# A change to a kernel

A Trainium2 kernel in Tile. Each change is traced through the code before it is run; then its result is given, and at the end why.

## The inputs

From the reference program:

~~~python
D_MODEL = 1024
BATCH = 1
SEQ = 256
DEPTH = 2
N_MIXERS = 2
N_CONV_LAYERS = (DEPTH + 1) // 2
N_MLA_LAYERS = DEPTH // 2
N_DENSE_LAYERS = (DEPTH + 1) // 2
N_MOE_LAYERS = DEPTH // 2
CONV_WIDTH = 3
N_HEADS = 8
QK_NOPE_DIM = 128
QK_ROPE_DIM = 64
QK_HEAD_DIM = QK_NOPE_DIM + QK_ROPE_DIM
V_HEAD_DIM = 128
Q_LORA_RANK = 384
KV_LORA_RANK = 256
ROPE_THETA = 10000.0
Q_BLOCK = 128
D_FF_DENSE = 2816
N_EXPERTS = 8
TOP_K = 2
D_FF_EXPERT = 2048
EPS = 1e-6
DEPTH_2 = 1
HEAD_DIM = 64
A_Q_HEADS = 8
A_KV_HEADS = 2
A_GROUP = A_Q_HEADS // A_KV_HEADS
B_HEADS = 4
B_V_DIM = 2 * HEAD_DIM
A_Q = A_Q_HEADS * HEAD_DIM
A_KV = A_KV_HEADS * HEAD_DIM
B_QK = B_HEADS * 2 * HEAD_DIM
B_V = B_HEADS * B_V_DIM
MIX_WIDTH = A_Q + B_V
IN_WIDTH = A_Q + 2 * A_KV + 2 * B_QK + B_V
D_FF = 4 * D_MODEL
GRID_W = 64
REL_BUCKETS = 32
REL_MAX_DIST = 128
_drawn_inputs = setup_inputs
def setup_inputs(seed=0):
    out = dict(first_inputs(seed))
    for name, value in second_inputs(seed + 1).items():
        if name != "x":
            out[name + "_2"] = value
    return out
def setup_inputs(seed=0):
    import zlib
    import numpy as np
    out = dict(_drawn_inputs(seed))
    spreads = {}
    factors = {'mla_q_a_norm': 8.0,
     'mla_kv_a_norm': 5.695,
     'mla_q_norm': 8.0,
     'mla_k_norm': 7.214,
     'a_q_norm_g_2': 8.0,
     'a_k_norm_g_2': 8.0,
     'b_k_norm_g_2': 10.461,
     'lambda_q1_2': 8.717,
     'lambda_k2_2': 24.414,
     'b_q_norm_g_2': 2.696,
     'b_subln_g_2': 5.709,
     'mlp_norm_g_2': 2.717}
    for name, (base, spread) in spreads.items():
        noise = np.random.default_rng([zlib.crc32(name.encode()), seed]).standard_normal(out[name].shape)
        drawn = base * np.exp(spread * noise) if base else spread * noise
        out[name] = __import__('jax').numpy.asarray(drawn.astype(out[name].dtype))
    for name, factor in factors.items():
        out[name] = (out[name] * factor).astype(out[name].dtype)
    return out
~~~

## The kernel

This version passes the check below. Parts that the changes do not touch are left out, as marked.

~~~python
import math
from contextlib import ExitStack, contextmanager
import numpy as np
import concourse.bass as bass
import concourse.tile as tile
from concourse import mybir
from concourse._compat import with_exitstack
F32 = mybir.dt.float32
F32R = mybir.dt.float32r
BF16 = mybir.dt.bfloat16
I32 = mybir.dt.int32
AF = mybir.ActivationFunctionType
OP = mybir.AluOpType
AX = mybir.AxisListType
P = 128
T = 256
D = 1024
KD = D // P
EPS = 1e-6
NEG = float(np.finfo(np.float32).min)
H, NOPE, ROPE, QK, DV = 8, 128, 64, 192, 128
QL, KL = 384, 256
FF = 2816
E, FE = 8, 2048
FF2 = 4096
LAMBDA_INIT = 0.8 - 0.6 * math.exp(-0.3 * 0)
RAW_BUFS = 7
UNIT_BUFS = 5
AHEAD = 1
MORE_BUFS = 3
IN_ORDER = (512, 0, 768, 1280, 256, 1024, 1536, 1792, 2048)
OUT_AT = (10, 12, 13)
OUT_ORDER = (0, 512, 256, 768)
@with_exitstack
def block_kernel(ctx: ExitStack, tc: tile.TileContext, i, out):
    nc = tc.nc
    const = ctx.enter_context(tc.tile_pool(name="const", bufs=1))
    small = ctx.enter_context(tc.tile_pool(name="small", bufs=2))
    raws = ctx.enter_context(tc.tile_pool(name="raws", bufs=RAW_BUFS))
    units = ctx.enter_context(tc.tile_pool(name="units", bufs=UNIT_BUFS))
    acts = ctx.enter_context(tc.tile_pool(name="acts", bufs=2))
    hts = ctx.enter_context(tc.tile_pool(name="hts", bufs=1))
    psum = ctx.enter_context(tc.tile_pool(name="psum", bufs=8, space=bass.MemoryType.PSUM))
    dram = ctx.enter_context(tc.tile_pool(name="dram", bufs=1, space=bass.MemoryType.DRAM))
    def bank(name="bank"):
        return psum.tile([P, 512], F32, tag="b", name=name)
    def mm(o, lhsT, rhs, start, stop):
        return nc.tensor.matmul(o, lhsT, rhs, start=start, stop=stop)
    def blocks(n, width=P):
        return [slice(k * width, (k + 1) * width) for k in range(n)]
    x = const.tile([P, 2, D], F32, name="x")
    for ns in blocks(2, 512):
        nc.sync.dma_start(x[:, 0, ns], i["x"][0, :P, ns])
    def row_bcast(pool, src, n, name, queue=nc.scalar, **kw):
        t = pool.tile([P, n], F32, name=name, **kw)
        queue.dma_start(t, bass.AP(tensor=src.tensor, offset=src.offset, ap=[[0, P], [1, n]]))
        return t
    gain_rows = iter([i["norm_mix"][0], i["norm_ffn"][0], i["norm_mix"][1], i["norm_ffn"][1],
                      i["attn_norm_g_2"][0], i["mlp_norm_g_2"][0]])
    def next_gain(queue=nc.scalar):
        src = next(gain_rows, None)
        return None if src is None else row_bcast(acts, src, D, "gain", queue, bufs=1)
    gain = []
    first_gain = next(gain_rows)
    for ns in blocks(2, 512):
        nc.sync.dma_start(x[:, 1, ns], i["x"][0, P:, ns])
    @contextmanager
    def behind(*instructions):
        with ExitStack() as stack:
            for ins in instructions:
                stack.enter_context(tc.issue_after(ins.ins))
            yield
    fence, halves = [], []
    more, turn = [], [0]
    def load(src, a, b):
        pool = raws
        if more:
            pool = more[0] if turn[0] % (RAW_BUFS + MORE_BUFS) >= RAW_BUFS else raws
            turn[0] += 1
        t = pool.tile([P, 2048], F32, tag="raw", name="raw")
        v = t[:, : a * b].rearrange("p (a b) -> p a b", a=a)
        nc.sync.dma_start(v, src.rearrange("(a p) b -> p a b", p=P))
        return v
    def split(v):
        a, b = v.shape[1], v.shape[2]
        hi = units.tile([P, 1024], F32R, tag="hi", name="w_hi")
        lo = units.tile([P, 1024], F32R, tag="lo", name="w_lo")
        hv = hi[:, : a * b].rearrange("p (a b) -> p a b", a=a)
        lv = lo[:, : a * b].rearrange("p (a b) -> p a b", a=a)
        with behind(*fence):
            halves[:] = [nc.scalar.copy(hv, v),
                         nc.vector.tensor_tensor(lv, v, hv.bitcast(F32), op=OP.subtract)]
        return hv, lv
    def rows_of(w, order=None):
        for c in order or range(0, w.shape[0], 256):
            v = load(w[c : c + 256, :], 2, D)
            for k in range(2):
                yield split(v[:, k : k + 1])
    def columns_of(w):
        for c in range(0, w.shape[1], 256):
            v = load(w[:, c : c + 256], KD, 256)
            for fs in blocks(2):
                yield split(v[:, :, fs])
    def chunks(n):
        wide = n // 512
        cuts = [512] * (wide - 1) + [n % 512] * (n % 512 > 0) + [512]
        return [slice(sum(cuts[:k]), sum(cuts[: k + 1])) for k in range(len(cuts))]
    def chunk_of(w, cs):
        width = cs.stop - cs.start
        for rs in blocks(width // 256, D * 256 // width):
            v = load(w[rs, cs], 2048 // width, width)
            for k in blocks(2, 1024 // width):
                yield split(v[:, k])
    def up_and_down(ups, w_down, part=chunk_of):
        lower = rows_of(w_down)
        behind = 0
        for cs in chunks(w_down.shape[0]):
            for u in ups:
                yield from part(u, cs)
            for _ in range(behind):
                yield next(lower)
            behind = (cs.stop - cs.start) // P
        yield from lower
# ... lines 124 to 126 left out
        for _ in range(0, KD, 2):
# ... lines 128 to 169 left out
    def get():
        while len(ready) <= AHEAD:
            ready.append(next(stream, None))
        return ready.pop(0)
    def prepare(n):
        while len(ready) < n:
            ready.append(next(stream))
    def hilo(hi, lo, src, scale=None):
        if scale is None:
            nc.scalar.copy(hi, src)
            nc.vector.tensor_tensor(lo, src, hi.bitcast(F32), op=OP.subtract)
        else:
            nc.scalar.activation(hi, src, AF.Copy, scale=scale)
            nc.vector.scalar_tensor_tensor(lo, src, scale, hi.bitcast(F32), op0=OP.mult, op1=OP.subtract)
    def mm3(o, a_hi, a_lo, w_hi, w_lo, start, stop):
        mm(o, a_hi, w_hi, start, False)
        mm(o, a_lo, w_hi, False, False)
        mm(o, a_hi, w_lo, False, stop)
    def proj_T(h, fresh=False):
        o = bank().rearrange("p (f t) -> p f t", f=2)
        for f in range(2):
            hi, lo = get()
            late, early = ((hi, h[1]), (lo, h[0])) if fresh and f == 0 else ((lo, h[0]), (hi, h[1]))
            for k in range(KD):
                mm(o[:, f], hi[:, k], h[0][:, k], k == 0, False)
            for k in range(KD):
                mm(o[:, f], early[0][:, k], early[1][:, k], False, False)
            for k in range(KD):
                mm(o[:, f], late[0][:, k], late[1][:, k], False, k == KD - 1)
        return o
    def proj(h, width, fresh=None, midway=None):
        n = 1024 // width
        banks = [bank()[:, :width] for _ in range(2)]
# ... lines 203 to 211 left out
        for k0 in range(0, KD, n):
# ... lines 213 to 220 left out
    def new_acc():
        return [[bank("acc") for _ in range(2)] for _ in range(2)]
    def down(acc, parts, first=False, last=0, done=None, midway=None):
        def one(t, n, a, k, w, start, stop):
            ts, ns = slice(t * P, (t + 1) * P), slice(n * 512, (n + 1) * 512)
            mm3(acc[t][n], a[0][:, k, ts], a[1][:, k, ts], w[0][:, 0, ns], w[1][:, 0, ns], start, stop)
# ... lines 227 to 242 left out
    ident = const.tile([P, P], F32, name="ident")
# ... lines 244 to 246 left out
    mhalf = const.tile([P, 32], F32, name="mhalf")
    nc.vector.memset(mhalf, -0.5)
    warm = const.tile([P, 1], F32, name="warm")
    nc.scalar.activation(warm, mhalf[:, 0:1], AF.Square)
    cols = const.tile([P, 64], F32, name="cols")
    col_of = {}
    def turn_rows(rows, r, n):
        b = bank()
        nc.tensor.transpose(b[:, :n], rows, ident[:n, :n])
        nc.vector.tensor_copy(cols[:, r : r + n], b[:, :n])
    def columns(pool):
        rows = pool.tile([5, P], F32, name="rows")
        r = 0
        for name, src, n in (
            ("gq", i["mla_q_norm"][0][0:NOPE], 1), ("gk", i["mla_k_norm"][0][0:NOPE], 1),
            ("sub", i["b_subln_g_2"][0], 1), ("bq", i["b_q_norm_g_2"][0], 1), ("bk", i["b_k_norm_g_2"][0], 1),
        ):
# ... lines 264 to 275 left out
    def col(name):
        r0, n = col_of[name]
        return cols[:, r0 : r0 + n]
    def power(ms, m):
        rs = small.tile([P, 32], F32, name="rs")
        nc.gpsimd.tensor_tensor(rs[:, :m], ms, mhalf[:, :m], op=OP.pow)
        return rs[:, :m]
    def h_pair(name="hT"):
        t = hts.tile([P, KD, 2, T], F32R, tag="hT", name=name)
        return t[:, :, 0], t[:, :, 1]
    def first_norm(g):
        hi, lo = h_pair()
        xn = acts.tile([P, 2, D], F32, tag="xn", name="xn", bufs=1)
        factors = []
        for t in range(2):
            ss = small.tile([P, 2], F32, name="ss")
            for n, ns in enumerate(blocks(2, 512)):
                nc.scalar.activation(xn[:, t, ns], x[:, t, ns], AF.Square, accum_out=ss[:, n : n + 1])
            ms = small.tile([P, 1], F32, name="ms")
# ... lines 295 to 298 left out
        for t, ts in enumerate(blocks(2)):
# ... lines 300 to 312 left out
        return hi, lo
    def turned_in(hi, lo, src, k0, n):
        v = bank()[:, : n * P].rearrange("p (k t) -> p k t", k=n)
        for k, ks in enumerate(blocks(n)):
            nc.tensor.transpose(v[:, k], src[:, ks], ident)
        copy = nc.scalar.copy(hi[:, k0 : k0 + n], v)
        return lambda: (copy, nc.vector.tensor_tensor(lo[:, k0 : k0 + n], v, hi[:, k0 : k0 + n].bitcast(F32),
                                                      op=OP.subtract))
    class Entry:
        def __init__(self):
            self.both = hts.tile([P, KD, 2, T], F32R, tag="hT", name="hT")
            self.h = self.both[:, :, 0], self.both[:, :, 1]
            self.xg = acts.tile([P, 2, D], F32, tag="xn", name="xg", bufs=1)
            self.ss, self.ms, self.rs = (small.tile([P, 2], F32, name=n) for n in ("ss", "ms2", "rs2"))
        def half(self, t, acc=None):
            if t:
                self.second = acc
            else:
                self.enter(0, acc)
        def finish(self):
            self.enter(1, self.second)
            gain[0] = next_gain()
        def enter(self, t, acc):
            g, ts = gain[0], blocks(2)[t]
            left = []
            for n, ns in enumerate(blocks(2, 512)):
                if acc is not None:
                    nc.vector.tensor_tensor(x[:, t, ns], x[:, t, ns], acc[n], op=OP.add)
                nc.vector.tensor_tensor(self.xg[:, t, ns], x[:, t, ns], g[:, ns], op=OP.mult)
                left.append(turned_in(*(v[:, :, ts] for v in self.h), self.xg[:, t, ns], 4 * n, 4))
            for rest in left:
                fence[:] = rest()
            junk = acts.tile([P, D], BF16, tag="sg", name="junk")
            nc.scalar.activation(junk, x[:, t], AF.Square, accum_out=self.ss[:, t : t + 1])
            ms = self.ms[:, t : t + 1]
            nc.vector.tensor_scalar(ms, self.ss[:, t : t + 1], 1.0 / D, EPS, op0=OP.mult, op1=OP.add)
            nc.gpsimd.tensor_tensor(self.rs[:, t : t + 1], ms, mhalf[:, :1], op=OP.pow)
    mla_const = ExitStack()
    latent = mla_const.enter_context(tc.tile_pool(name="latent", bufs=1))
    mla_tab = latent.tile([P, 2, 4, 64], F32, name="mla_tab")
    axial_tab = const.tile([P, 2, 4, 64], F32, name="axial_tab")
    causal = latent.tile([P, 384], F32, name="causal")
    low_gain = latent.tile([P, QL + KL], F32, name="low_gain")
    lam = const.tile([P, 2], F32, name="lam")
    nlam = const.tile([P, 1], F32, name="nlam")
    wide_d = dram.tile([P, 4, 512], F32, name="wide_d")
    def mla_tables(pool):
        invf = row_bcast(pool, i["c_invf"], 32, "invf")
        posi = pool.tile([P, 2], I32, name="posi")
# ... lines 362 to 369 left out
        posf = pool.tile([P, 2], F32, name="posf")
        nc.vector.tensor_copy(posf, posi)
        angles = pool.tile([P, 2, 2, 32], F32, name="angles")
# ... lines 373 to 375 left out
        turns = pool.tile([P, 2, 32], F32, name="turns")
        whole = pool.tile([P, 2, 32], I32, name="whole")
# ... lines 378 to 385 left out
        over = pool.tile([P, 2, 32], F32, name="over")
# ... lines 387 to 395 left out
        sines = pool.tile([P, 2, 2, 32], F32, name="sines")
        nc.scalar.activation(sines, angles, AF.Sin)
        sin, cos = sines[:, 0], sines[:, 1]
        nsin = pool.tile([P, 2, 32], F32, name="nsin")
# ... lines 400 to 409 left out
    def axial_tables(pool):
        axcs = pool.tile([P, 2, 2, 64], F32, name="axcs")
# ... lines 412 to 423 left out
    def bias_rows(pool):
        rb = pool.tile([32, 4], F32, name="rb")
        nc.scalar.dma_start(rb, i["rel_bias_2"])
        onehot = pool.tile([32, 512], F32, name="onehot")
        nc.scalar.dma_start(onehot, i["c_bucket"])
        yield
        wide = pool.tile([4, 512], F32, name="wide")
        b = bank()
        mm(b[:4], rb, onehot, True, True)
        nc.vector.tensor_copy(wide, b[:4])
        nc.scalar.dma_start(wide_d.rearrange("p h c -> h p c"), wide[:, None, :].to_broadcast([4, P, 512]))
    def lambda_sums(pool):
        lams = [row_bcast(pool, i[f"lambda_{n}_2"][0], 64, f"lam_{n}") for n in ("q1", "k1", "q2", "k2")]
        yield
        lj = pool.tile([P, 64], F32, name="lj")
        for s in range(2):
            nc.vector.scalar_tensor_tensor(lj, lams[2 * s], 1.0, lams[2 * s + 1], op0=OP.mult, op1=OP.mult,
                                           accum_out=lam[:, s : s + 1])
    def negated_lambda():
        nc.scalar.activation(lam, lam, AF.Exp)
        nc.vector.tensor_tensor(nlam, lam[:, 1:2], lam[:, 0:1], op=OP.subtract)
        nc.vector.tensor_scalar(nlam, nlam, -LAMBDA_INIT, None, op0=OP.add)
    wr_hi, wr_lo = (const.tile([P, KD, E], F32R, name=f"wr_{s}") for s in ("hi", "lo"))
    def router_parts(pool):
        wr = pool.tile([P, KD, E], F32, name="wr")
        nc.scalar.dma_start(wr, i["moe_router"][0].rearrange("(k p) e -> p k e", p=P))
        yield
        hilo(wr_hi, wr_lo, wr)
    with tc.tile_pool(name="conv", bufs=2) as cp:
        row = cp.tile([1, D], F32, name="row", bufs=1)
        nc.scalar.dma_start(row, bass.AP(tensor=first_gain.tensor, offset=first_gain.offset, ap=[[D, 1], [1, D]]))
        rows = cp.tile([24, P], F32, name="rows", bufs=1)
        nc.scalar.dma_start(rows, i["conv_w"][0].rearrange("k (r p) -> (k r) p", p=P))
        one = cp.tile([1, P], F32, name="one", bufs=1)
        nc.vector.memset(one, 1.0)
        g = [bank() for _ in range(2)]
        for b, ns in zip(g, blocks(2, 512)):
# ... lines 461 to 464 left out
        y = [cp.tile([P, KD, T], F32R, name=f"y_{s}", bufs=1) for s in ("hi", "lo")]
        for f0 in range(0, KD, 2):
            pc = proj_T(h, f0 == 0)
            c_sb = cp.tile([P, 2, T], F32, name="c_sb")
# ... lines 469 to 473 left out
            v = cp.tile([P, 2, T + 2], F32, name="v")
            nc.vector.memset(v[:, :, 0:2], 0.0)
            nc.vector.tensor_tensor(v[:, :, 2:], c_sb, pu, op=OP.mult)
            cv = cp.tile([P, 2, T], F32, name="cv")
# ... lines 478 to 484 left out
            yv = cp.tile([P, 2, T], F32, name="yv")
# ... lines 486 to 488 left out
        entry = Entry()
        down(acc, [(y, k) for k in range(KD)], True, 4, entry.half)
    def ffn(n_ff, make, done):
        acc, waiting, turn = None, [], None
        sizes = [cs.stop - cs.start for cs in chunks(n_ff)]
        parts = lambda made, size: [(made, k) for k in range(size // P)]
        for n, size in enumerate(sizes):
            first_turn = turn
            turn = make(size, n == 0, (lambda: waiting.append(first_turn())) if n == 1 else None)
            if n:
                acc = acc or new_acc()
                down(acc, parts(waiting.pop(0), sizes[n - 1]), n == 1, midway=lambda: waiting.append(turn()))
        down(acc, parts(waiting.pop(0), size), False, 4, done)
    def new_parts(pool, shape):
        return [pool.tile(shape, F32R, name=f"a_{s}") for s in ("hi", "lo")]
    def token_major(pool, made, width):
        n = width // P
        a = [v[:, :n] for v in new_parts(pool, [P, 4, T])]
        for t, ts in enumerate(blocks(2)):
            turned_in(a[0][:, :, ts], a[1][:, :, ts], made[t], 0, n)()
        return a
    h, rs = entry.h, entry.rs
    with tc.tile_pool(name="parts0", bufs=2) as parts, tc.tile_pool(name="tables", bufs=1) as tp:
# ... lines 512 to 514 left out
        def gated(width, first, midway):
            pg = proj(h, width, entry.finish if first else None, midway)
            sg = [acts.tile([P, 512], F32, tag="sg", name="sg")[:, :width] for _ in range(2)]
# ... lines 518 to 528 left out
        def leave(t, acc):
            if t == 0:
                later.append(Entry())
            later[0].half(t, acc)
        ffn(FF, gated, leave)
    entry = later[0]
    h, ms, rs = entry.h, entry.ms, entry.rs
    with tc.tile_pool(name="mla", bufs=1) as mp, tc.tile_pool(name="heads", bufs=2) as hp:
        acc = new_acc()
        cut = ((0, QL), (QL, KL + ROPE))
        for k0 in range(0, KD, 4):
# ... lines 540 to 548 left out
        room = acts.tile([P, 2, D], F32, tag="xn", name="room", bufs=1)
        kr, junk = (room[:, :, c : c + ROPE] for c in (640, 704))
        low = [mp.tile([P, 5, T], F32R, name=f"low_{s}") for s in ("hi", "lo")]
        cqT, ckvT = ([v[:, c] for v in low] for c in (slice(0, 3), slice(3, 5)))
        for t, ts in enumerate(blocks(2)):
# ... lines 554 to 559 left out
        ss = mp.tile([P, 4], F32, name="ss4")
        low_ms = mp.tile([P, 2, 2], F32, name="low_ms")
        low_junk = acts.tile([P, D], BF16, tag="sg", name="junk")
# ... lines 563 to 565 left out
        eps_ms = mp.tile([P, 2], F32, name="eps_ms")
# ... lines 567 to 570 left out
        rkv = mp.tile([P, 2], F32, name="rkv")
        nc.gpsimd.tensor_tensor(rkv, low_ms[:, 1], mhalf[:, :2], op=OP.pow)
        krs = mp.tile([P, 2], F32, name="krs")
        nc.vector.tensor_tensor(krs, low_ms[:, 1], rkv, op=OP.mult)
        nc.vector.tensor_tensor(krs, krs, rs, op=OP.mult)
        ssr = mp.tile([P, 2], F32, name="ssr")
# ... lines 577 to 581 left out
        nc.vector.tensor_scalar(low_ms[:, 0], low_ms[:, 0], QK * EPS, None, op0=OP.mult)
        def rotate(dst, src, tab, n, tmp):
            a, b = (v[:, None, :].to_broadcast([P, n, 64]) for v in tab)
            nc.vector.tensor_tensor(tmp, src, a, op=OP.mult)
            nc.vector.tensor_tensor(dst[:, :, 0:32], src[:, :, 32:64], b[:, :, 0:32], op=OP.mult)
            nc.vector.tensor_tensor(dst[:, :, 32:64], src[:, :, 0:32], b[:, :, 32:64], op=OP.mult)
            nc.gpsimd.tensor_tensor(dst, dst, tmp, op=OP.add)
        kr1 = mla_tab[:, :, 2:3]
        krt = mp.tile([P, 1, ROPE], F32, name="krt")
        for t in range(2):
            rotate(kr1[:, t], kr[:, t, None, :], (mla_tab[:, t, 2], mla_tab[:, t, 3]), 1, krt)
        oT = [mp.tile([P, H, T], F32R, name=f"o_{s}") for s in ("hi", "lo")]
        def two_heads(p):
# ... lines 595 to 604 left out
            ss = hp.tile([P, 2, 2, 2], F32, name="ss8")
            q_sb = hp.tile([P, 2, 384], F32, name="q_sb")
# ... lines 607 to 618 left out
            r8 = hp.tile([P, 2, 2, 2], F32, name="r8")
# ... lines 620 to 622 left out
            v_sb = acts.tile([P, 512], F32, tag="sg", name="v_sb").rearrange("p (t h d) -> p t h d", t=2, h=2)
# ... lines 624 to 634 left out
            qT = hp.tile([P, 3, T], F32, name="qT")
            kT = hp.tile([P, 3, T], F32, name="kT")
# ... lines 637 to 655 left out
            for hh, b in enumerate(banks):
                s = hp.tile([P, 384], F32, name="s", bufs=4)
                mx = hp.tile([P, 2], F32, name="mx", bufs=4)
                sm = hp.tile([P, 2], F32, name="sm", bufs=4)
# ... lines 660 to 667 left out
            for s, sm in probs:
                late[1] = nc.vector.reciprocal(sm, sm)
                share = hp.tile([P, 2, P], F32, name="share", bufs=4)
# ... lines 671 to 674 left out
            for (s, sm), share in zip(probs, shares):
# ... lines 676 to 678 left out
                pT = hp.tile([P, 384], F32, name="pT", bufs=4)
# ... lines 680 to 687 left out
        def advance(tasks):
            for task in list(tasks):
                if next(task, tasks) is tasks:
                    tasks.remove(task)
        acc = None
# ... lines 693 to 695 left out
        while step < H // 2 or tasks:
            if step < H // 2:
                tasks.append(two_heads(step))
            if step == H // 2 + 4:
                negated_lambda()
                acc = new_acc()
                fence[:] = late
                down(acc, [(oT, k) for k in range(4)], True)
            advance(tasks)
            step += 1
        entry = Entry()
        down(acc, [(oT, k) for k in range(4, 8)], False, 4, entry.half)
    mla_const.close()
    with ExitStack() as moe:
        room_y = moe.enter_context(tc.tile_pool(name="raws2", bufs=MORE_BUFS))
        more.append(room_y)
        ep = moe.enter_context(tc.tile_pool(name="moe", bufs=1))
        slots = ep.tile([P, T], F32, name="slots")
        nc.gpsimd.iota(slots, pattern=[[1, T]], base=-4096, channel_multiplier=0, allow_small_or_imprecise_dtypes=True)
        pos = ep.tile([P, 2, E], F32, name="pos")
        gate = ep.tile([P, 2, E, 2], F32, name="gate")
        most_i = ep.tile([P, 1], I32, name="most_i")
        h_hi, h_lo = (ep.tile([P, 2, D], F32R, name=f"h_{s}") for s in ("hi", "lo"))
        NC = FE // 512
        with tc.tile_pool(name="route", bufs=1) as rp:
            ones = rp.tile([P, P], BF16, name="ones")
            nc.gpsimd.memset(ones, 1.0)
            before = rp.tile([P, P], BF16, name="before")
            nc.gpsimd.affine_select(before, ones, pattern=[[1, P]], base=0, channel_multiplier=-1,
                                    compare_op=OP.is_gt, fill=0.0)
            least = rp.tile([P, 2, E, E], F32, name="least")
            nc.gpsimd.memset(least, 0.0)
            nc.gpsimd.affine_select(least, least, pattern=[[0, 2], [1, E], [-1, E]], base=0, channel_multiplier=0,
                                    compare_op=OP.is_gt, fill=float(np.finfo(np.float32).tiny))
            h, xn, rs = entry.h, entry.xg, entry.rs
            pl = bank()[:, : 2 * E].rearrange("p (t e) -> p t e", t=2)
            halved = []
            for t, ts in enumerate(blocks(2)):
                if t:
                    entry.finish()
                for j, (s, w) in enumerate(((0, wr_hi), (0, wr_lo), (1, wr_hi))):
                    for k in range(KD):
                        mm(pl[:, t], h[s][:, k, ts], w[:, k], j + k == 0, j == 2 and k == KD - 1)
                halved = [nc.scalar.copy(h_hi[:, t], xn[:, t])]
                nc.gpsimd.tensor_tensor(h_lo[:, t], xn[:, t], h_hi[:, t].bitcast(F32), op=OP.subtract)
            lg = rp.tile([P, 2, E], F32, name="lg")
            nc.vector.tensor_copy(lg, pl)
            me = lg[:, :, :, None].to_broadcast([P, 2, E, E])
            other = lg[:, :, None, :].to_broadcast([P, 2, E, E])
            ahead = rp.tile([P, 2, E, E], F32, name="ahead")
            nc.vector.tensor_tensor(ahead, other, me, op=OP.subtract)
            nc.vector.tensor_tensor(ahead, ahead, least, op=OP.is_ge)
            rank = rp.tile([P, 2, E], F32, name="rank")
            nc.vector.tensor_reduce(rank, ahead, axis=AX.X, op=OP.add)
            selb = rp.tile([P, 2, E], BF16, name="selb")
            nc.vector.tensor_scalar(selb, rank, 2.0, None, op0=OP.is_lt)
            pp = bank()[:, : 3 * E].rearrange("p (t e) -> p t e", t=3)
            mm(pp[:, 2], ones, selb[:, 0], True, False)
            mm(pp[:, 2], ones, selb[:, 1], False, True)
            mm(pp[:, 0], before, selb[:, 0], True, True)
            mm(pp[:, 1], ones, selb[:, 0], True, False)
            mm(pp[:, 1], before, selb[:, 1], False, True)
            most = rp.tile([P, 1], F32, name="most")
            nc.vector.tensor_reduce(most, pp[:, 2], axis=AX.X, op=OP.max)
            nc.vector.tensor_copy(most_i, most)
            nc.vector.scalar_tensor_tensor(pos, selb, -4096.0, pp[:, 0:2], op0=OP.mult, op1=OP.add)
            def gates(name):
                mx = rp.tile([P, 2], F32, name=f"mx_{name}")
                nc.vector.tensor_reduce(mx, lg, axis=AX.X, op=OP.max, negate=True)
                nc.vector.tensor_tensor(mx, mx, rs, op=OP.mult)
                sm = rp.tile([P, 2, 2], F32, name=f"sm_{name}")
                eg = rp.tile([P, 2, E], F32, name=f"eg_{name}")
                for t in range(2):
                    nc.scalar.activation(eg[:, t], lg[:, t], AF.Exp, bias=mx[:, t : t + 1], scale=rs[:, t : t + 1],
                                         accum_out=sm[:, 0, t : t + 1])
                nc.vector.reciprocal(sm[:, 0], sm[:, 0])
                for t in range(2):
                    nc.vector.scalar_tensor_tensor(eg[:, t], eg[:, t], sm[:, 0, t : t + 1], selb[:, t],
                                                   op0=OP.mult, op1=OP.mult)
                nc.vector.tensor_reduce(sm[:, 1], eg, axis=AX.X, op=OP.add)
                nc.vector.reciprocal(sm[:, 1], sm[:, 1])
                for t in range(2):
                    nc.vector.tensor_scalar(gate[:, t, :, 0], eg[:, t], sm[:, 1, t : t + 1], None, op0=OP.mult)
                    nc.vector.tensor_copy(gate[:, t, :, 1], rs[:, t : t + 1].to_broadcast([P, E]))
            chosen = [None]
            def choice(e0):
                pick = ep.tile([P, 2, 2, P], F32R, name="pick", bufs=2)
                for t in range(2):
                    chosen[0] = nc.vector.tensor_tensor(pick[:, t], slots[:, None, :P].to_broadcast([P, 2, P]),
                                                        pos[:, t, e0 : e0 + 2, None].to_broadcast([P, 2, P]),
                                                        op=OP.is_equal)
                return pick
            def the_rest():
# ... lines 789 to 791 left out
                with tc.If(n_most > P, label="rest"):
                    gates("rest")
                    with tc.For_i(0, E * NC) as g:
                        e, c = g // NC, g % NC
                        pick2 = ep.tile([P, 2, P], F32, tag="pick", name="pick2", bufs=2)
                        put2 = ep.tile([P, T], F32, tag="put", name="put2", bufs=2)
                        g2 = ep.tile([P, 2], F32, tag="gslot", name="g2", bufs=2)
                        room = hts.tile([P, 4, D], F32, tag="hT", name="room")
                        x2, y2 = room[:, 0].rearrange("p (k s) -> p k s", k=KD), room[:, 1]
                        a2, sg = room[:, 2, :512].rearrange("p (f s) -> p f s", f=4), room[:, 3, 512:]
                        def streamed(src, k):
                            w = (room[:, 2, 512:], room[:, 3, :512])[k % 2]
                            nc.gpsimd.dma_start(w, src)
                            return w
                        for t in range(2):
# ... lines 807 to 809 left out
                        for t, ts in enumerate(blocks(2)):
                            nc.tensor.transpose(b[:, ts], pick2[:, t], ident)
                        nc.vector.tensor_copy(put2, b[:, :T])
                        ge = ep.tile([P, 2, 1, 2], F32, tag="ge", name="ge", bufs=1)
                        nc.vector.tensor_copy(ge, gate[:, :, bass.ds(e, 1)])
# ... lines 815 to 817 left out
                        nc.vector.tensor_copy(g2, b[:, 0:2])
                        for k0 in range(0, KD, 4):
                            v = bank().rearrange("p (k s) -> p k s", k=4)
                            for k in range(4):
                                ks = slice((k0 + k) * P, (k0 + k + 1) * P)
                                for t in range(2):
                                    mm(v[:, k], xn[:, t, ks], pick2[:, t], t == 0, t == 1)
                            nc.vector.tensor_copy(x2[:, k0 : k0 + 4], v)
                        both = []
                        for w_all in (wg_all, wu_all):
                            b = bank()
                            for k, ks in enumerate(blocks(KD)):
                                w = streamed(w_all[bass.ds(e, 1), ks, bass.ds(c * 512, 512)]
                                             .rearrange("e p f -> p (e f)"), k)
                                mm(b, x2[:, k], w, k == 0, k == KD - 1)
                            both.append(b)
                        nc.scalar.activation(sg, both[0], AF.Silu, scale=g2[:, 1:2])
                        nc.vector.scalar_tensor_tensor(sg, both[1], g2[:, 1:2], sg, op0=OP.mult, op1=OP.mult)
# ... lines 836 to 838 left out
                        nc.vector.tensor_copy(a2, bt.rearrange("p (f s) -> p f s", f=4))
                        yb = [bank("yb") for _ in range(2)]
                        for f in range(4):
                            for n, ns in enumerate(blocks(2, 512)):
                                w = streamed(wd_all[bass.ds(g * 512 + f * P, P), ns], n)
                                mm(yb[n], a2[:, f], w, f == 0, f == 3)
                        for n, ns in enumerate(blocks(2, 512)):
                            nc.vector.tensor_scalar(y2[:, ns], yb[n], g2[:, 0:1], None, op0=OP.mult)
                        for t, ts in enumerate(blocks(2)):
                            for ns in blocks(2, 512):
                                b = bank()
                                mm(b, put2[:, ts], y2[:, ns], True, True)
                                nc.vector.tensor_tensor(x[:, t, ns], x[:, t, ns], b, op=OP.add)
            tc.mark_branch_hint_location("rest")
            pick = choice(0)
            the_rest()
            x_hi, x_lo = h_pair("xT")
            fence[:] = [*halved, *chosen]
            gates("all")
        parts = moe.enter_context(tc.tile_pool(name="parts1", bufs=2))
        def gather(pick):
            for src, dst, copy in ((h_hi, x_hi, nc.scalar.copy), (h_lo, x_lo, nc.vector.tensor_copy)):
                for k0 in range(0, KD, 2):
                    v = bank().rearrange("p (k s) -> p k s", k=2)
                    for k in range(2):
                        ks = slice((k0 + k) * P, (k0 + k + 1) * P)
                        for t in range(2):
                            mm(v[:, k], src[:, t, ks], pick[:, t].rearrange("p e s -> p (e s)"), t == 0, t == 1)
                    copy(dst[:, k0 : k0 + 2], v)
        def placing(pick, e):
            put = ep.tile([P, T], F32R, name="put", bufs=2)
            gslot = ep.tile([P, 2], F32, name="gslot", bufs=2)
            b = bank()
            for t, ts in enumerate(blocks(2)):
                nc.tensor.transpose(b[:, ts], pick[:, t, e % 2].bitcast(F32), ident)
            for t in range(2):
                mm(b[:, T : T + 2], pick[:, t, e % 2].bitcast(F32), gate[:, t, e], t == 0, t == 1)
            nc.scalar.copy(put, b[:, :T])
            nc.vector.tensor_copy(gslot, b[:, T : T + 2])
            return put, gslot
        def wide(xe):
            b = bank()
            for k0 in range(0, KD, 2):
                w = get()
                for k in range(2):
                    mm3(b, xe[0][:, k0 + k], xe[1][:, k0 + k], w[0][:, k], w[1][:, k], k0 + k == 0, k0 + k == KD - 1)
            return b
        def gated_y(place, yb, last):
            y = room_y.tile([P, 2, D], F32R, tag="raw", name="y") if last else \
                acts.tile([P, 2, D], F32R, tag="xn", name="y", bufs=1)
            for n, ns in enumerate(blocks(2, 512)):
                hilo(y[:, 0, ns], y[:, 1, ns], yb[n], place[1][:, 0:1])
            return place[0], y
        def scatter(put, y, done=None):
            places = [(t, n) for t in range(2) for n in range(2)]
            last = []
            for t, n in sorted(places, key=lambda v: v if done else v[::-1]):
                ts, ns = blocks(2)[t], blocks(2, 512)[n]
                b = bank()
                with behind(*last):
                    mm(b, put[:, ts], y[:, 0, ns], True, False)
                    product = mm(b, put[:, ts], y[:, 1, ns], False, True)
                    add = nc.vector.tensor_tensor(x[:, t, ns], x[:, t, ns], b, op=OP.add)
                if done:
                    last = [product, add]
                if done and n == 1:
                    done(t)
        gather(pick)
        a = yb = place = done = None
        for g in range(E * NC + 1):
            e, c = divmod(g, NC)
            if g < E * NC:
                xe = [v[:, :, blocks(2)[e % 2]] for v in (x_hi, x_lo)]
                if c == 0:
                    new_place = placing(pick, e)
                bg = wide(xe)
                sg = acts.tile([P, 512], F32, tag="sg", name="sg")
# ... lines 916 to 919 left out
            if done is not None:
                scatter(*done)
                done = None
            if g:
                c0 = (g - 1) % NC
                if c0 == 0:
                    yb = [bank("yb") for _ in range(2)]
                for k in range(4):
                    w = get()
                    for n, ns in enumerate(blocks(2, 512)):
                        mm3(yb[n], a[0][:, k], a[1][:, k], w[0][:, 0, ns], w[1][:, 0, ns],
                            c0 + k == 0, c0 == NC - 1 and k == 3)
                if g == E * NC:
                    prepare(3)
                if c0 == NC - 1:
                    done = gated_y(place, yb, g == E * NC)
            if g < E * NC:
                if c == 0:
                    place = new_place
                if c == NC - 1 and e % 2 == 1 and e + 1 < E:
                    pick = choice(e + 1)
                    gather(pick)
# ... lines 942 to 945 left out
                hilo(a[0], a[1], bt.rearrange("p (f s) -> p f s", f=4))
        entry = Entry()
        def enter(t):
            entry.half(t)
            prepare(4)
        scatter(*done, enter)
    h, ms, norm_rs = entry.h, entry.ms, entry.rs
    with tc.tile_pool(name="two", bufs=1) as bp, tc.tile_pool(name="heads2", bufs=2) as hp:
        aqT = bp.tile([P, 4, T], F32, name="aqT")
        akT = bp.tile([P, 2, T], F32, name="akT")
        bqT = bp.tile([P, 4, T], F32, name="bqT")
        bkT = bp.tile([P, 4, T], F32, name="bkT")
        va = bp.tile([P, 2, P], F32, name="va")
        vb = bp.tile([P, 2, 512], F32, name="vb")
        raq = bp.tile([P, 2, 2, 4], F32, name="raq")
        rbq = bp.tile([P, 2, 2, 4], F32, name="rbq")
        mT = [bp.tile([P, KD, T], F32R, name=f"m_{s}") for s in ("hi", "lo")]
        eps_ms = bp.tile([P, 2, 2], F32, name="eps_ms")
        bias = []
        def rest_of_entry():
            entry.finish()
            for n, eps in enumerate((EPS, 64 * EPS)):
                nc.vector.tensor_scalar(eps_ms[:, n], ms, eps, None, op0=OP.mult)
            bias.append(acts.tile([P, 2, 4, T], F32, tag="xn", name="bias", bufs=1))
            for t in range(2):
                nc.scalar.dma_start(
                    bias[0][:, t],
                    bass.AP(tensor=wide_d.tensor, offset=wide_d.offset + 255 - t * P,
                            ap=[[2047, P], [512, 4], [1, T]]))
        def columns_in():
            o = bank().rearrange("p (t c) -> p t c", t=2)
            ws = (get(), get())
            for t, ts in enumerate(blocks(2)):
                if t and not bias:
                    rest_of_entry()
                for k in range(KD):
                    w = ws[k // 4]
                    mm3(o[:, t], h[0][:, k, ts], h[1][:, k, ts], w[0][:, k % 4], w[1][:, k % 4], k == 0, k == KD - 1)
            return o
        def square_sums(v, n):
            sq = hp.tile([P, 2, n, 64], F32, name="sq", bufs=1)
            nc.scalar.activation(sq, v, AF.Square)
            ss = hp.tile([P, 2, n], F32, name="ss64")
            nc.vector.tensor_reduce(ss, sq, axis=AX.X, op=OP.add)
            return ss
        def power_of(dst, ss, a, n):
            for t in range(2):
                nc.vector.tensor_scalar(ss[:, t], ss[:, t], a, eps_ms[:, n, t : t + 1], op0=OP.mult, op1=OP.add)
            n = ss.shape[2]
            nc.gpsimd.tensor_tensor(dst, ss, mhalf[:, : 2 * n].rearrange("p (t h) -> p t h", t=2), op=OP.pow)
        def rotate2(dst, src, tab, n):
            tmp = hp.tile([P, 2, n, 64], F32, name="tmp2", bufs=1)
            for t in range(2):
                nc.vector.tensor_tensor(tmp[:, t], src[:, t], axial_tab[:, t, tab, None, :].to_broadcast([P, n, 64]),
                                        op=OP.mult)
                sv = axial_tab[:, t, tab + 1].rearrange("p (a s d) -> p a s d", a=2, s=2)
                dv, xv = (z[:, t].rearrange("p h (a s d) -> p h a s d", a=2, s=2) for z in (dst, src))
                for s in range(2):
                    nc.vector.tensor_tensor(dv[:, :, :, s], xv[:, :, :, 1 - s],
                                            sv[:, None, :, s].to_broadcast([P, n, 2, 16]), op=OP.mult)
            nc.gpsimd.tensor_tensor(dst, dst, tmp, op=OP.add)
        def turn(dst, y, copy):
            v = bank().rearrange("p (j t) -> p j t", j=2)
            for t, ts in enumerate(blocks(2)):
                for j in range(2):
                    nc.tensor.transpose(v[:, j, ts], y[:, t, j], ident)
            copy(dst, v)
        def keys_a():
            o = columns_in()
# ... lines 1015 to 1019 left out
            rs = hp.tile([P, 2, 2], F32, name="rs2")
            power_of(rs, ss, 1.0 / 64, 0)
            y = hp.tile([P, 2, 2, 64], F32, name="yk", bufs=1)
            rotate2(y, v, 2, 2)
            yd = hp.tile([P, 2, 2, 2, 64], F32, name="yd", bufs=1)
            for c in range(2):
                nc.vector.tensor_tensor(yd[:, :, :, c], y, rs[:, :, :, None].to_broadcast([P, 2, 2, 64]), op=OP.mult)
            yield
            turn(akT, yd.rearrange("p t j c d -> p t j (c d)"), nc.scalar.copy)
        def queries_a(u):
            o = columns_in()
            v = o.rearrange("p t (h d) -> p t h d", h=4)
            ss = square_sums(v, 4)
            yield
            power_of(raq[:, u], ss, 1.0, 1)
            y = hp.tile([P, 2, 4, 64], F32, name="yq")
            rotate2(y, v, 0, 4)
            yield
            turn(aqT[:, 2 * u : 2 * u + 2], y.rearrange("p t (j c) d -> p t j (c d)", j=2), nc.vector.tensor_copy)
        def queries_b(u):
            o = columns_in()
            v = o.rearrange("p t (h d) -> p t h d", h=4)
            ss = square_sums(v, 4)
            y = hp.tile([P, 2, 256], F32, name="yq")
            nc.scalar.copy(y, o)
            yield
            power_of(rbq[:, u], ss, 1.0, 1)
            yield
            turn(bqT[:, 2 * u : 2 * u + 2], y.rearrange("p t (j c) -> p t j c", j=2), nc.vector.tensor_copy)
        def keys_b(u):
            o = columns_in()
            v = o.rearrange("p t (h d) -> p t h d", h=4)
            ss = square_sums(v, 4)
            yield
            rs = hp.tile([P, 2, 4], F32, name="rs4")
            power_of(rs, ss, 1.0 / 64, 0)
            y = hp.tile([P, 2, 4, 64], F32, name="yq")
            nc.vector.tensor_tensor(y, v, rs[:, :, :, None].to_broadcast([P, 2, 4, 64]), op=OP.mult)
            yield
            turn(bkT[:, 2 * u : 2 * u + 2], y.rearrange("p t (j c) d -> p t j (c d)", j=2),
                 lambda d, s: nc.scalar.activation(d, s, AF.Copy, scale=col("bk")))
        def values_b(u):
            o = columns_in()
            for t in range(2):
                nc.scalar.activation(vb[:, t, u * 256 : (u + 1) * 256], o[:, t], AF.Copy, scale=norm_rs[:, t : t + 1])
            yield
        def scores(qT, kT, j, jk):
            res = [bank().rearrange("p (t k) -> p t k", t=2) for _ in range(2)]
            for t, ts in enumerate(blocks(2)):
                for c, rows in enumerate(blocks(2, 64)):
                    mm(res[c][:, t], qT[rows, j, ts], kT[rows, jk], True, True)
            return res
        def turned(s, copy):
            v = bank().rearrange("p (k q) -> p k q", k=2)
            for t, ts in enumerate(blocks(2)):
                for k, ks in enumerate(blocks(2)):
                    nc.tensor.transpose(v[:, k, ts], s[:, t, ks], ident)
            pT = hp.tile([P, 2, T], F32, name="pT", bufs=3)
            copy(pT, v)
            return pT
        def heads_a(j):
            probs = []
            for c, b in enumerate(scores(aqT, akT, j, j // 2)):
                s = hp.tile([P, 2, T], F32, name="s", bufs=5)
                rq = raq[:, j // 2, :, 2 * (j % 2) + c]
                mx = hp.tile([P, 2], F32, name="mx", bufs=4)
                nc.vector.tensor_reduce(mx, b, axis=AX.X, op=OP.max, negate=True)
                nc.vector.tensor_tensor(mx, mx, rq, op=OP.mult)
                sm = hp.tile([P, 2], F32, name="sm", bufs=4)
# ... lines 1089 to 1105 left out
        def heads_b(hh):
            probs = []
            for c, b in enumerate(scores(bqT, bkT, hh, hh)):
                s = hp.tile([P, 2, T], F32, name="s", bufs=5)
                rq = rbq[:, hh // 2, :, 2 * (hh % 2) + c]
                mx = hp.tile([P, 2], F32, name="mx", bufs=4)
                sm = hp.tile([P, 2], F32, name="sm", bufs=4)
# ... lines 1113 to 1135 left out
            ss = hp.tile([P, 2], F32, name="ssb")
            mb = hp.tile([P, 2, P], F32, name="mb")
# ... lines 1138 to 1140 left out
            rs = hp.tile([P, 2], F32, name="rsb")
# ... lines 1142 to 1148 left out
        at = {0: [keys_a()], 1: [queries_a(0)], 2: [queries_b(0)], 3: [keys_b(0), heads_a(0)],
              4: [queries_a(1), heads_a(1)], 5: [queries_b(1), heads_b(0)], 6: [keys_b(1), heads_b(1)],
              7: [values_b(0), heads_a(2)], 8: [values_b(1), heads_a(3), heads_b(2)], 9: [heads_b(3)]}
# ... lines 1152 to 1162 left out
        entry = Entry()
        down(acc, [(mT, k) for k in (6, 7)], False, 2, entry.half)
    with tc.tile_pool(name="parts2", bufs=2) as parts:
        def squared(width, first, midway):
# ... lines 1167 to 1169 left out
            for f0 in range(0, width // P, 2):
# ... lines 1171 to 1181 left out
                r = acts.tile([P, 2, T], F32, tag="sg", name="r")
# ... lines 1183 to 1188 left out
        def store(t, acc):
            if t == 0:
                nc.vector.reciprocal(entry.rs, entry.ms)
            for n, ns in enumerate(blocks(2, 512)):
                nc.vector.scalar_tensor_tensor(x[:, t, ns], acc[n], entry.rs[:, t : t + 1], x[:, t, ns],
                                               op0=OP.mult, op1=OP.add)
                nc.sync.dma_start(out[0, t * P : (t + 1) * P, ns], x[:, t, ns])
# ... lines 1196 to 1214 left out
_INS = [
# ... lines 1216 to 1221 left out
def kernel(**inputs):
# ... lines 1223 to 1227 left out
    for name, a in given.items():
        arrays[f"in_{name}_dram"] = a
        aps[name] = nc.dram_tensor(f"in_{name}_dram", a.shape, mybir.dt.from_np(a.dtype), kind="ExternalInput").ap()
    out = nc.dram_tensor("out_0_dram", (1, T, D), F32, kind="ExternalOutput").ap()
# ... lines 1232 to 1236 left out
~~~

## The check

Each version is built for the chip and then run in the instruction-level simulator with its race detector on. The run must end, and the outputs must be finite and agree with the reference within bounds. A version can fail by a data race, a semaphore race, a deadlock, NaN or inf, wrong values, a read of memory that it has not written, or a refusal by the build. The simulator fills memory that was never written with NaN and refuses most reads of bytes that still belong to an earlier tile. Tile gives a tile its slot at its first write; tiles of one tag take their slots in the order in which the code first writes them, while other ready work may be reordered; a deadlock over slots is found when the kernel is built.

## Change 1, to the kernel above

~~~diff
--- before.py
+++ after.py
@@ -794,7 +794,7 @@
                     with tc.For_i(0, E * NC) as g:
                         e, c = g // NC, g % NC
                         pick2 = ep.tile([P, 2, P], F32, tag="pick", name="pick2", bufs=2)
-                        put2 = ep.tile([P, T], F32, tag="put", name="put2", bufs=2)
+                        put2 = ep.tile([P, T], F32, tag="put", name="put2", bufs=3)
                         g2 = ep.tile([P, 2], F32, tag="gslot", name="g2", bufs=2)
                         room = hts.tile([P, 4, D], F32, tag="hT", name="room")
                         x2, y2 = room[:, 0].rearrange("p (k s) -> p k s", k=KD), room[:, 1]
@@ -857,16 +857,16 @@
             gates("all")
         parts = moe.enter_context(tc.tile_pool(name="parts1", bufs=2))
         def gather(pick):
-            for src, dst, copy in ((h_hi, x_hi, nc.scalar.copy), (h_lo, x_lo, nc.vector.tensor_copy)):
+            for src, dst in ((h_hi, x_hi), (h_lo, x_lo)):
                 for k0 in range(0, KD, 2):
                     v = bank().rearrange("p (k s) -> p k s", k=2)
                     for k in range(2):
                         ks = slice((k0 + k) * P, (k0 + k + 1) * P)
                         for t in range(2):
                             mm(v[:, k], src[:, t, ks], pick[:, t].rearrange("p e s -> p (e s)"), t == 0, t == 1)
-                    copy(dst[:, k0 : k0 + 2], v)
+                    nc.scalar.copy(dst[:, k0 : k0 + 2], v)
         def placing(pick, e):
-            put = ep.tile([P, T], F32R, name="put", bufs=2)
+            put = ep.tile([P, T], F32R, name="put", bufs=3)
             gslot = ep.tile([P, 2], F32, name="gslot", bufs=2)
             b = bank()
             for t, ts in enumerate(blocks(2)):
@@ -883,28 +883,26 @@
                 for k in range(2):
                     mm3(b, xe[0][:, k0 + k], xe[1][:, k0 + k], w[0][:, k], w[1][:, k], k0 + k == 0, k0 + k == KD - 1)
             return b
-        def gated_y(place, yb, last):
-            y = room_y.tile([P, 2, D], F32R, tag="raw", name="y") if last else \
-                acts.tile([P, 2, D], F32R, tag="xn", name="y", bufs=1)
+        def gated_y(place, yb, odd):
+            y = (room_y if odd else acts).tile([P, 2, D], F32R, tag="raw" if odd else "xn", name="y",
+                                               **({} if odd else {"bufs": 1}))
             for n, ns in enumerate(blocks(2, 512)):
                 hilo(y[:, 0, ns], y[:, 1, ns], yb[n], place[1][:, 0:1])
             return place[0], y
-        def scatter(put, y, done=None):
-            places = [(t, n) for t in range(2) for n in range(2)]
-            last = []
-            for t, n in sorted(places, key=lambda v: v if done else v[::-1]):
-                ts, ns = blocks(2)[t], blocks(2, 512)[n]
-                b = bank()
-                with behind(*last):
-                    mm(b, put[:, ts], y[:, 0, ns], True, False)
-                    product = mm(b, put[:, ts], y[:, 1, ns], False, True)
-                    add = nc.vector.tensor_tensor(x[:, t, ns], x[:, t, ns], b, op=OP.add)
-                if done:
-                    last = [product, add]
-                if done and n == 1:
-                    done(t)
+        def rows_back(rows, t):
+            ts, banks = blocks(2)[t], [bank() for _ in range(2)]
+            (put0, y0), (put1, y1) = rows
+            for put, y, s in ((put0, y0, 0), (put0, y0, 1), (put1, y1, 0), (put1, y1, 1)):
+                for b, ns in zip(banks, blocks(2, 512)):
+                    mm(b, put[:, ts], y[:, s, ns], y is y0 and s == 0, y is y1 and s == 1)
+            return banks
+        def scatter(rows):
+            for t in range(2):
+                for b, ns in zip(rows_back(rows, t), blocks(2, 512)):
+                    nc.vector.tensor_tensor(x[:, t, ns], x[:, t, ns], b, op=OP.add)
         gather(pick)
-        a = yb = place = done = None
+        a = yb = place = None
+        rows = []
         for g in range(E * NC + 1):
             e, c = divmod(g, NC)
             if g < E * NC:
@@ -917,9 +915,9 @@
                 nc.scalar.activation(sg, bg, AF.Silu, scale=slot_rs)
                 bu = wide(xe)
                 nc.vector.scalar_tensor_tensor(sg, bu, slot_rs, sg, op0=OP.mult, op1=OP.mult)
-            if done is not None:
-                scatter(*done)
-                done = None
+            if len(rows) == 2:
+                scatter(rows)
+                rows = []
             if g:
                 c0 = (g - 1) % NC
                 if c0 == 0:
@@ -929,10 +927,9 @@
                     for n, ns in enumerate(blocks(2, 512)):
                         mm3(yb[n], a[0][:, k], a[1][:, k], w[0][:, 0, ns], w[1][:, 0, ns],
                             c0 + k == 0, c0 == NC - 1 and k == 3)
-                if g == E * NC:
-                    prepare(3)
                 if c0 == NC - 1:
-                    done = gated_y(place, yb, g == E * NC)
+                    prepare(2)
+                    rows.append(gated_y(place, yb, len(rows) == 1))
             if g < E * NC:
                 if c == 0:
                     place = new_place
@@ -945,10 +942,9 @@
                 a = new_parts(parts, [P, 4, P])
                 hilo(a[0], a[1], bt.rearrange("p (f s) -> p f s", f=4))
         entry = Entry()
-        def enter(t):
-            entry.half(t)
-            prepare(4)
-        scatter(*done, enter)
+        for t in range(2):
+            entry.half(t, rows_back(rows, t))
+        prepare(4)
     h, ms, norm_rs = entry.h, entry.ms, entry.rs
     with tc.tile_pool(name="two", bufs=1) as bp, tc.tile_pool(name="heads2", bufs=2) as hp:
         aqT = bp.tile([P, 4, T], F32, name="aqT")
~~~

### Trace

**Step 1. Hunks in order.**
- `put2`: `bufs=2` becomes `bufs=3` for tag "put" in pool `ep`.
- `gather`: both halves now leave PSUM through `nc.scalar.copy`. The copy of `x_lo` moves from VectorE to ScalarE.
- `placing`: `put` also becomes `bufs=3`.
- `gated_y`: `odd` chooses `room_y` tag "raw", otherwise `acts` tag "xn" with `bufs=1`. Before, only the last expert went to `room_y`.
- `scatter` now takes two experts. New `rows_back` makes two banks per `t`, with four products accumulated in each.
- Main loop: `rows` replaces `done`. `scatter(rows)` runs at two entries, and `prepare(2)` runs at each expert's end.
- Tail: `entry.half(t, rows_back(rows, t))` for both `t`, then `prepare(4)`. Before, the last `scatter` added into `x` and called `enter`.

**Step 2. Tag "put" with three slots.** `NC` is 4 and `E` is 8, so `g` runs from 0 to 32. `placing(pick, 0)` is at g=0, `placing(pick, 1)` at g=4, and `placing(pick, 2)` at g=8. `scatter(rows)` for experts 0 and 1 stands later within trip g=8, after both `wide` calls. At that point put0, put1 and put2 are all live, which is three tiles on three slots. At g=12 put3 needs a slot, and put0 and put1 were last read in g=8. Both users of the tag name 3. The growth is 256 fp32, 1 KiB a partition, and the total cannot be formed from the printed lines.

`gslot` stays at two. gslot0 is last read by `gated_y` at g=4, before gslot2 is written at g=8, so two slots hold.

**Step 3. `gather`.** `nc.scalar.copy(dst[:, k0 : k0 + 2], v)` reads an fp32 bank and writes an F32R tile in SBUF. The `x_hi` half already used that operation and those types. The Trainium skill's page on PSUM lists ScalarE as a reader of PSUM at any dtype. The value of `h_lo` picked by a one-hot F32R operand goes through the same conversion on output as `x_hi`. Each `v` block has its own `start`, and blocks k=0 and k=1 use disjoint columns, one finishing before the next starts. No fault here.

**Step 4. `rows_back` arithmetic.** For one `t` the four trips are (put0, y0, 0), (put0, y0, 1), (put1, y1, 0), (put1, y1, 1). `start` is `y is y0 and s == 0`, true on the first trip only. `stop` is `y is y1 and s == 1`, true on the last only. `y0` and `y1` are distinct tile objects, so the identity tests separate them. The two banks interleave, but they are two PSUM tiles, so one group's `start` cannot clear the other's bits. The sum is hi plus lo of both experts, which is what two old scatters added.

**Step 5. Which buffer each `y` takes.** `rows.append(gated_y(place, yb, len(rows) == 1))` is met at g=4, 8, 12, ..., 32.
- g=4, expert 0: `rows` is empty, so `odd` is False and `y` is in `acts` tag "xn".
- g=8, expert 1: `scatter` was skipped because `len(rows)` is 1, so `odd` is True and `y` is in `room_y`.
- g=9: `len(rows) == 2`. This corrects Step 2: the scatter of experts 0 and 1 falls in trip g=9, not g=8. The live count for "put" is still three, because put3 comes at g=12.
- g=12, expert 2: `acts` again. y of expert 0 was read last at g=9, so the single "xn" slot is free.
- g=28, expert 6: `acts`, "xn".
- g=32, expert 7: `room_y`. The loop ends with `rows` holding both.

**Step 6. Do the loads jam on `room_y`?** `room_y` has three "raw" slots, shared with `load`, and y of expert 1 holds one from g=8 to g=9. Between those points weights are still fetched for `wide` at g=9. Later loads have two other slots in that pool and the seven of `raws`, and each load is released by its `split`. The `y` write depends only on weights traced earlier. No cycle comes from this.

**Step 7. The tail, by hand.** `entry = Entry()` creates `self.xg` with `acts.tile([P, 2, D], F32, tag="xn", name="xg", bufs=1)`: the same pool, tag and single slot as y of expert 6. The slot is claimed at the first write.

Trip t=0: `rows_back(rows, 0)` traces eight matmuls that read `y0[:, s, ns]` and `y1[:, s, ns]`. Then `half(0, banks)` calls `self.enter(0, acc)`. For n=0 it adds `acc[0]` into `x`, then does `nc.vector.tensor_tensor(self.xg[:, t, ns], x[:, t, ns], g[:, ns], op=OP.mult)`. That is the first write of `xg`, and it needs the "xn" slot.

Trip t=1: `rows_back(rows, 1)` traces matmuls that read `y0` again, with `put0[:, 128:256]`. These are accessors of y of expert 6 and stand after the first write of `xg`.

So is the slot free when `xg` wants it? Its release depends on every accessor of `y0`, those of trip t=1 included. The first write of `xg` therefore waits for the t=1 matmuls.

**Step 8. Could the t=1 matmuls be moved ahead?** They read `put0`, `y0`, `put1` and `y1`, none of which depends on `xg`, so on data alone they are ready. Their outputs are two new tiles of tag "b". Between them and the t=0 banks the code creates the banks of `turned_in`, through `v = bank()[:, : n * P]`, first written by `nc.tensor.transpose(v[:, k], src[:, ks], ident)` with `src` = `self.xg[:, t, ns]`. Tiles of one tag are first written in code order, so the t=1 banks cannot be claimed before the two `turned_in` banks.

The circle is: `xg` first write → release of y of expert 6 → t=1 matmuls → their banks → `turned_in` banks → transposes that read `xg`. Eight PSUM slots do not help, because the order binds rather than the count.

**Step 9. How the old code escaped.** The last `y` went to `room_y` under `if last`, and the one before it in "xn" had been scattered within the loop. `enter` at t=0 could then write `xg` while later products read only `room_y`. The new code leaves an "xn" tile live across that write.

**Step 10. Remaining places.** `half(1, ...)` stores the banks in `self.second`, and `rest_of_entry` calls `entry.finish()`, which adds them into `x`. That use is sound and holds two banks into the first `columns_in`. `prepare(2)` and `prepare(4)` only pull the stream earlier.

**Step 11. Forecast.** The arithmetic, slots of "put", and engine choices hold. The fault is the single "xn" slot, wanted by `xg` while y of expert 6 still has readers that cannot overtake. It holds on every schedule and is met while slots are allotted, so the build should stop with a deadlock before any value is computed.

Verdict before the run: it deadlocks (chance of passing: 4 in 100).

### Result

The version deadlocked.

~~~text
DeadlockException: Deadlock detected!
Tile gain_9140 (needed by I-9141, InstDMACopy from kernel.py::56) is waiting for a slot of tag 'gain' (without tag= or offset=, a tile's tag is its name) of pool 'acts' (bufs=1); all of that tag's slots are held by gain_3715.
Tile xg_9017 (needed by I-9032, InstTensorTensor from kernel.py::341) is waiting for a slot of tag 'xn' of pool 'acts' (bufs=1); all of that tag's slots are held by y_8513.
Tile raw_9815 (needed by I-9816, InstDMACopy from kernel.py::82) is waiting for a slot of tag 'raw' (without tag= or offset=, a tile's tag is its name) of pool 'raws' (bufs=7); all of that tag's slots are held by raw_9063, raw_9194, raw_9275, raw_9349, raw_9448, raw_9567, raw_9694.
If the tiles on a line above must be live at the same time, raise bufs= for their tag or give some of them another tag.
  line 1228, in kernel: with tile.TileContext(nc) as tc:
~~~

## Trying a fix

Step 7 with Step 8 found it: `xg_9017` waits for the one "xn" slot of `acts`, held by `y_8513`, expert 6's. The waiting "gain" and "raw" tiles follow behind. Keeping expert 6's `y` out of "xn" would break the circle; `room_y` already has three slots.

~~~diff
--- before.py
+++ after.py
@@ -930,5 +930,5 @@
                 if c0 == NC - 1:
                     prepare(2)
-                    rows.append(gated_y(place, yb, len(rows) == 1))
+                    rows.append(gated_y(place, yb, len(rows) == 1 or g >= E * NC - NC))
             if g < E * NC:
                 if c == 0:
~~~

At g=28 and g=32 both `y` tiles now go to `room_y`, so "xn" is free once the scatter at g=25 has read expert 4's `y`. The new risk is `room_y`: two of three slots stay held into the tail. A load is followed by its own splits, and the tail's products need no later load, so the slots left should suffice. The left-out stream lines keep some doubt. No pool grows. Chance of passing: 84 in 100.

The patched version passed the check.

The run confirms that the circle is gone; the patched version was not run on a chip. The patch cures the fault for the check: expert 6's `y` no longer holds the slot that `xg` wants. It gives up the alternation for the last pair and one `room_y` slot for loads from g=28. A second "xn" slot, 8 KiB a partition, is another place to mend, its fit untested. That the loads' splits free the slots left rests partly on left-out stream lines.

## Why change 1 failed

Two rules stated with the check decide the case: Tile gives a tile its slot at its first write, and tiles of one tag are first written in code order. The second is what keeps the ready products of t=1 behind the transposes that read `xg`; no line of the message names tag "b", so that link is read from the code. Before the change, every reader of the tile that then held "xn" was traced before the first write of `xg`.

On a chip. The build stops while the instructions are being ordered, so no program exists and nothing reaches a chip.

The trace in hindsight. The forecast was right, and Steps 7 and 8 decided it: the slot of "xn" and the fixed order of "b" banks.

Step 2 is false where it says the scatter "stands later within trip g=8" and that put0 and put1 "were last read in g=8". At g=8 `rows` holds one entry when tested, so both belong to g=9. Step 5 corrects the first. Three slots of "put" still suffice, since put3 comes at g=12.

The counts that Steps 5, 7 and 8 use hold: `gated_y` at g=4, 8, ..., 32, eight matmuls per `t`, two `turned_in` banks. The result agrees with Step 7 on the holder of "xn". Step 6 is borne out where it finds no cycle through `room_y`: the patched version places one more `y` there, expert 6's, and still passes.

To carry over. When a change leaves readers of an old tile after the first write of a new tile that needs the old one's slot, check that none of those readers depends, by data or by the first-write order of any tag, on something that waits for the new tile.
